# A change to a kernel

A Trainium2 kernel in raw Bass. Each change is traced through the code before it is run; then its result is given, and at the end why.

## The inputs

From the reference program:

~~~python
D_MODEL = 4096
BATCH = 1
SEQ = 256
DEPTH = 1
HEAD_DIM = 128
Q_BLOCK = 128
SUPER_LEN = 1024
ROPE_THETA = 10000.0
NORM_EPS = 1e-6
SB_HEADS = 4
DSA_HEADS = 4
DSA_KV_HEADS = 1
DSA_IDX_HEADS = 4
DSA_IDX_DIM = 64
DSA_TOPK = 256
NSA_HEADS = 4
NSA_KV_HEADS = 1
NSA_CMP_LEN = 32
NSA_CMP_STRIDE = 16
NSA_SLC_LEN = 32
NSA_N_SEL = 8
NSA_WINDOW = 512
NSA_FORCED_SCORE = 1e4
DIL_PATTERNS = ((128, 1), (512, 4), (2048, 16))
DIL_GROUPS = len(DIL_PATTERNS)
DIL_HEADS_PER_GROUP = 2
DIL_MAX_WINDOW = max(w for w, _ in DIL_PATTERNS)
N_BRANCHES = 4
GATE_RANK = 256
PEER_HEADS = 8
PEER_N_KEYS = 64
PEER_EXPERTS = PEER_N_KEYS ** 2
PEER_KEY_DIM = 128
PEER_TOPK = 16
SB_W = SB_HEADS * HEAD_DIM
DSA_Q_W = DSA_HEADS * HEAD_DIM
DSA_KV_W = DSA_KV_HEADS * HEAD_DIM
DSA_IQ_W = DSA_IDX_HEADS * DSA_IDX_DIM
NSA_Q_W = NSA_HEADS * HEAD_DIM
NSA_KV_W = NSA_KV_HEADS * HEAD_DIM
DIL_Q_W = DIL_GROUPS * DIL_HEADS_PER_GROUP * HEAD_DIM
DIL_KV_W = DIL_HEADS_PER_GROUP * HEAD_DIM
def setup_inputs(seed: int = 0) -> dict:
    key = jax.random.key(seed)
    ks = jax.random.split(key, 16)
    def nrm(k, shape, scale):
        return jax.random.normal(k, shape, jnp.float32) * scale
    return {
        'x': nrm(ks[0], (BATCH, SEQ, D_MODEL), 1.0),
        'norm_mix': 1.0 + nrm(ks[1], (DEPTH, D_MODEL), 0.02),
        'w_in': nrm(ks[2], (DEPTH, D_MODEL, IN_WIDTH), D_MODEL ** -0.5),
        'qk_gain': 1.0 + nrm(ks[3], (DEPTH, N_QK_GAINS, HEAD_DIM), 0.02),
        'nsa_pe': nrm(ks[4], (DEPTH, 2, NSA_CMP_LEN, HEAD_DIM), 0.1),
        'nsa_w1': nrm(ks[5], (DEPTH, 2, NSA_CMP_LEN, HEAD_DIM, HEAD_DIM), (NSA_CMP_LEN * HEAD_DIM) ** -0.5),
        'nsa_w2': nrm(ks[6], (DEPTH, 2, HEAD_DIM, HEAD_DIM), HEAD_DIM ** -0.5),
        'gate_down': nrm(ks[7], (DEPTH, D_MODEL, GATE_RANK), D_MODEL ** -0.5),
        'gate_up': nrm(ks[8], (DEPTH, N_BRANCHES, GATE_RANK, D_MODEL), GATE_RANK ** -0.5),
        'w_branch': nrm(ks[9], (DEPTH, BRANCH_WIDTH, D_MODEL), SB_W ** -0.5),
        'w_out': nrm(ks[10], (DEPTH, D_MODEL, D_MODEL), D_MODEL ** -0.5),
        'norm_ffn': 1.0 + nrm(ks[11], (DEPTH, D_MODEL), 0.02),
        'peer_wq': nrm(ks[12], (DEPTH, D_MODEL, PEER_HEADS * PEER_KEY_DIM), D_MODEL ** -0.5),
        'peer_subkeys': nrm(ks[13], (DEPTH, PEER_HEADS, 2, PEER_N_KEYS, PEER_KEY_DIM // 2), (PEER_KEY_DIM // 2) ** -0.5),
        'peer_u': nrm(ks[14], (DEPTH, PEER_EXPERTS, D_MODEL), D_MODEL ** -0.5),
        'peer_v': nrm(ks[15], (DEPTH, PEER_EXPERTS, D_MODEL), (PEER_HEADS * PEER_TOPK) ** -0.5),
    }
def setup_inputs(seed=0):
    import zlib
    import numpy as np
    out = dict(_drawn_inputs(seed))
    spreads = {}
    factors = {'norm_mix': 3.2, 'qk_gain': 8.0, 'nsa_pe': 3.708, 'norm_ffn': 23.199}
    for name, (base, spread) in spreads.items():
        noise = np.random.default_rng([zlib.crc32(name.encode()), seed]).standard_normal(out[name].shape)
        drawn = base * np.exp(spread * noise) if base else spread * noise
        out[name] = __import__('jax').numpy.asarray(drawn.astype(out[name].dtype))
    for name, factor in factors.items():
        out[name] = (out[name] * factor).astype(out[name].dtype)
    return out
~~~

## The kernel

This version passes the check below. Parts that the changes do not touch are left out, as marked.

~~~python
from dataclasses import dataclass
import numpy as np
import concourse.bass as bass
from concourse import mybir
F32 = mybir.dt.float32
F32R = mybir.dt.float32r
BF16 = mybir.dt.bfloat16
U32 = mybir.dt.uint32
ALU = mybir.AluOpType
ACT = mybir.ActivationFunctionType
AX = mybir.AxisListType.X
P = 128
S = 256
NT = S // P
D = 4096
KT = D // P
HD = 128
# ... lines 18 to 22 left out
B_Q, B_K, B_KC, B_IQ, B_IK, B_IW, B_CG, B_VC, B_V = 0, 512, 640, 768, 1024, 1088, 1092, 1104, 1232
C_Q, C_VS, C_VW = 1360, 2128, 2256
D_Q, D_V = 2384, 3408
Z_COL = 3664
A_Q, A_V = 3920, 4944
NCOL = 5456
NG1 = 11
# ... lines 30 to 32 left out
FIRST = NCOL - (NG1 - 1) * 512
def in_cols(g):
    return slice(max(FIRST + 512 * (g - 1), 0), FIRST + 512 * g)
def in_width(g):
    return 512 if g else FIRST
HEADS = {
# ... lines 39 to 42 left out
OUT_COL = {"b": B_Q, "c": C_Q, "d": D_Q, "a": A_Q}
RING = 4
LEAD = RING - 1
CPG = KT // 2
GRP = D // 512
MERGE = ("b", "c", "d", "a")
MIX_K = {"b": 4, "c": 4, "d": 2, "a": 4}
CH_MIX = NG1 * CPG
# ... lines 51 to 55 left out
CH_WQ = CH_OUT + GRP * CPG
CH_U = CH_WQ + 2 * CPG
# ... lines 58 to 75 left out
OUT_PAIRS = (Pair(0, CH_OUT, FAST[4:], 0), Pair(1, CH_OUT + 2 * CPG, FAST, 2))
V_PAIRS = (Pair(2, CH_V, FAST_LAST[5:], 8), Pair(3, CH_F, FAST_LAST, 10), Pair(4, CH_F + 2 * CPG, FAST_LAST, 17),
           Pair(5, CH_F + 4 * CPG, FAST_LAST, 24))
OUT_PLAIN = CH_OUT + 4 * CPG
# ... lines 80 to 98 left out
KB = 1024
NX2 = 24
HOT = 8
ROUNDS = S // HOT
B_READY, C_READY, D_READY, A_READY = 51, 83, 131, 179
# ... lines 104 to 113 stand in the diff
CMP_PART = (0, 1, 2, 3, 4, 5, 6, 7, 14, 15, 12, 13, 8, 9, 10, 11)
CMP_LOAD = {30: "a", 32: "b", 34: "c", 46: "d"}
CMP_SPLIT = [33 + 2 * k if k < 8 else 72 + 2 * (k - 8) for k in range(16)]
CMP_B = 66
CMP_HID = (69, 70, 83, 91)
CMP_OUT = 95
# ... lines 120 to 126 stand in the diff
CONST_AT = 22
WARM = 13
ROWS_AT, SQUARES_X, FIRST_OUT = (18, 20, 23, 25), (22, 24, 27, 29), 31
SQUARES_H = (CH_WQ + 5, CH_WQ + 8, CH_WQ + 10, CH_WQ + 13)
ROW_WIDTHS = ((0, 1, 16), (1, 2, 8), (3, 4, 4), (7, 8, 2), (15, 1, 1))
NPAIR = sum(n * w for _, n, w in ROW_WIDTHS)
# ... lines 133 to 149 left out
def raw_parts(m4):
    one, two = CPG // RING, CH_MIX // RING
    return m4 + 1 + (min(max(m4 + 1 - one, 0), two - one) if isinstance(m4, int) else two - one)
def chunk_width(s):
    return in_width(s // CPG) if s < CH_MIX else 512
def fast_count(pair, kp):
    return pair.first_t + pair.fast.index(kp)
# ... lines 157 to 160 left out
def build(nc, io):
    base = (nc.sbuf_base + 31) // 32 * 32
    XT0 = base
    RG0 = XT0 + 64 * KB
    MG0 = RG0 + 12 * RING * KB
    CN0 = MG0 + 32 * KB
    def at(name, shape, dt, off):
        return nc.alloc_sbuf_tensor_at(name, shape, dt, offset=off)
# ... lines 169 to 179 left out
    xt_raw = at("xt_raw", [P, KT, S], F32, MG0)
    rows = at("rows", [P, NT, D], F32, MG0)
    feat = {"c": at("feat_c", [P, 6, S], F32, MG0), "b": at("feat_b", [P, 7, S], F32, MG0 + 8 * KB),
            "d": at("feat_d", [P, 8, S], F32, MG0 + 8 * KB), "a": at("feat_a", [P, 8, S], F32, XT0),
            "i": at("idx_t", [P, 3, S], F32, MG0 + 16 * KB)}
    probs_of = [at(f"probs{h}", [P, 6, (h + 1) * P], F32, MG0 + 16 * KB) for h in range(NT)]
    probs_t = at("probs_t", [P, 2, 4, P], F32, MG0 + 22 * KB)
    sel_mask = at("sel_mask", [P, NT, S], F32, MG0 + 26 * KB)
    idx_tmp = at("idx_tmp", [P, S], F32, MG0 + 28 * KB)
    idx_sum = at("idx_sum", [P, S], F32, MG0 + 29 * KB)
    rope_tmp = at("rope_tmp", [P, 8 * HD], F32, MG0 + 28 * KB)
# ... lines 191 to 194 left out
    PJ0 = cursor[0]
    proj = const("proj", [P, NT, NCOL])
    row = NCOL * 4
    def over(name, shape, col):
        first = PJ0 + col * 4 // 512 * 512
        second = PJ0 + (row + col * 4 + (0 if col else 511)) // 512 * 512
        return at(name + "_hi", shape, F32R, first), at(name + "_lo", shape, F32R, second)
    warm = at("warm", [P, 5 * P], BF16, PJ0)
    ot = {b: over("ot_" + b, [P, NT, MIX_K[b], P], OUT_COL[b]) for b in MERGE}
    zt = over("zt", [P, NT, 2, P], D_Q + 512)
    tail0 = cursor[0]
    mix_rows = at("mix_rows", [P, 4, 4, NT, 32], F32, PJ0 + row)
    mix_blk = [at(f"mix_blk{i}", [P, 4, 256], F32, PJ0 + 4 * i * KB) for i in range(2)]
    mix_t = [at(f"mix_t{i}", [P, 4, 2, 2, NT, 32], F32, (PJ0 + row + 4 * KB, tail0 + 8 * KB)[i]) for i in range(2)]
    mix_d = [nc.dram_tensor(f"mix_blocks{i}", (4, 32, 4, 256), F32, kind="Internal").ap() for i in range(2)]
# ... lines 210 to 215 stand in the diff
    gains = const("gains", [P, 8, HD])
    cmp_mask = const("cmp_mask", [P, NT, NCMP])
    pe_t = const("pe_t", [P, 2, 32])
# ... lines 219 to 221 left out
    def cmp_at(i):
        if i >= 14:
            return PJ0 + (i - 14) * row + in_cols(4).start * 4
        return MG0 + 2 * KB * (i - (8 if 8 <= i < 12 else 1 if i >= 12 else 0))
# ... lines 226 to 229 left out
    cmp_pc = [at(f"cmp_pc{i}", [P, 3, 4, P], BF16, PJ0 + i // 4 * row + in_cols(5).start * 4 + i % 4 * 3 * KB)
              for i in range(8)]
    k_cmp = at("k_cmp", [NCMP, HD], F32, MG0 + 6 * KB)
    v_cmp = at("v_cmp", [NCMP, HD], F32, MG0 + 6 * KB + 512)
    k_sq = at("k_sq", [NCMP, HD], F32, MG0 + 7 * KB)
    kt_cmp = at("kt_cmp", [P, NCMP], F32, MG0 + 7 * KB + 512)
    stick_z = [at(f"stick_z{u}", [P, 2, STICK_W], F32, XT0 + (8 + 12 * u) * KB) for u in range(2)]
    stick_e = [at(f"stick_e{u}", [P, 2, STICK_W], F32, XT0 + (12 + 12 * u) * KB) for u in range(2)]
    stick_l = [at(f"stick_l{u}", [P, 2, STICK_W], F32, XT0 + (16 + 12 * u) * KB) for u in range(2)]
    strict = at("strict", [P, STICK_W], F32, XT0 + 32 * KB)
    tri = at("tri", [P, 2, P], F32, XT0 + 34 * KB)
    x2_hi = at("x2_hi", [P, NX2, S], F32R, PJ0)
    x2_lo = at("x2_lo", [P, NX2, S], F32R, PJ0 + NX2 * KB)
    x3_hi = at("x3_hi", [P, KT - NX2, S], F32R, XT0 + 40 * KB)
    x3_lo = at("x3_lo", [P, KT - NX2, S], F32R, XT0 + 48 * KB)
    cursor[0] = PJ0 + 2 * NX2 * KB
# ... lines 246 to 300 left out
    assert 4 * NF <= 28 and PJ0 + 56 * KB <= nc.sbuf_usable_end
    used = [0]
    def piece(n, parts=P):
        used[0] += n
        return small[0:parts, used[0] - n:used[0]]
    rstd_x, ms_x, ms_h, rstd_h = piece(2), piece(4), piece(4), piece(2)
    head_ms = {(b, h): piece(8) for b in "bcd" for h in range(NT)}
    head_rstd = {(b, h): piece(8) for b in "bcd" for h in range(NT)}
# ... lines 309 to 314 left out
    def sems(*names):
        return [nc.alloc_semaphore(n) for n in names]
    raw_loaded = sems(*(f"raw_loaded{i}" for i in range(RING)))
    hi_ready, lo_ready, chunk_used = sems("hi_ready", "lo_ready", "chunk_used")
# ... lines 319 to 327 left out
    stick_loaded, subkeys_loaded, iotas_loaded, stored = sems(
        "stick_loaded", "subkeys_loaded", "iotas_loaded", "stored")
    xt_hi_done, xt_lo_done = sems("xt_hi_done", "xt_lo_done")
# ... lines 331 to 336 stand in the diff
    probs_ready, probs_turned, probs_copied = sems("probs_ready", "probs_turned", "probs_copied")
    pv_done, out_hi_done, out_lo_done = sems("pv_done", "out_hi_done", "out_lo_done")
    cmp_blocks, cmp_hidden, cmp_act, cmp_out = sems("cmp_blocks", "cmp_hidden", "cmp_act", "cmp_out")
    cmp_square, cmp_rstd, cmp_normed, cmp_turned, cmp_ready = sems(
        "cmp_square", "cmp_rstd", "cmp_normed", "cmp_turned", "cmp_ready")
# ... lines 342 to 378 left out
    def s_tiles(pair, kp):
        q = FAST_LAST.index(kp)
        if pair in V_PAIRS:
            return [(s_hi[:, i, q, :], s_lo[:, i, q, :]) for i in range(4)]
        g, q = q // 4, q % 4
# ... lines 384 to 389 stand in the diff
        return tile.rearrange("p (h a j) -> p h a j", h=NT, a=4)
    def h_tile(k):
# ... lines 392 to 398 left out
    def evacuated(eng, group):
        eng.wait_ge(bank_free[group % 2], group // 2 + 1)
        if group:
            eng.wait_ge(bank_free[(group - 1) % 2], (group - 1) // 2 + 1)
# ... lines 403 to 413 left out
    MIX_STORE = {mix_end("a", n) + LEAD + 5 + i: (n, (2 * i, 2 * i + 1)) for n in range(GRP) for i in range(2)}
    MIX_LOAD = {mix_end("a", n) + LEAD + 8: n for n in range(GRP)}
    MIX_HI = {mix_end("a", n) + LEAD + 8: n for n in range(GRP)}
    ROW_END = {n: CH_OUT + {0: 2 * CPG, 1: 2 * CPG + 20, 2: 4 * CPG, 3: 4 * CPG + 10}.get(n, (n + 1) * CPG)
# ... lines 418 to 420 left out
    for n in range(GRP):
        for j in range(2):
            at_slot = {NX2 // 4: CH_WQ + LEAD, GRP - 1: CH_WQ + 11}.get(n, ROW_END[n] + LEAD + 9)
# ... lines 424 to 430 left out
    with nc.Block() as block:
        @block.sync
        def _(sp):
# ... lines 434 to 490 left out
            first, last = min(MIX_STORE) // RING * RING, -(-(max(MIX_LOAD) + 1) // RING) * RING
            stream(CH_MIX, first)
            last = max(last, OUT_PLAIN)
# ... lines 494 to 508 left out
            for i, (h, c0, c1) in enumerate(((0, 0, 512), (1, 0, 512), (0, 512, 1024), (1, 512, 768), (1, 768, 1024))):
                sp.wait_ge(block_free, 4 * (PAIRS - 1) + i + 1)
                sp.dma_start(io["out"][:, h, first + c0:first + c1],
                             h_rows[:, h, first + c0:first + c1]).then_inc(last_stored, 16)
            sp.wait_ge(last_stored, 16 * 5)
        @block.tensor
        def _(pe):
            def products(parity, chunk, slot, lhs, k0, width, first, last):
# ... lines 517 to 530 left out
                mm.then_inc(chunk_used, 1)
            def first_products(chunk, slot, width):
# ... lines 533 to 548 left out
                mm.then_inc(chunk_used, 1)
# ... lines 550 to 553 left out
            def branch_products(chunk, slot, lhs, k0, first, last, before):
# ... lines 555 to 557 left out
                for h in range(NT):
                    if first and h == 0 and before:
                        pe.wait_ge(term_half, before)
                    elif first:
                        bank(0, (GN_MIX + 1) // 2 + before)
# ... lines 563 to 569 left out
                    for j in range(2):
                        mm = pe.matmul(o, lhs(k0 + j, h)[0], wl[j], start=False, stop=last and j == 1)
                    if last and h == 0:
                        mm.then_inc(branch_half, 1)
                mm.then_inc(chunk_used, 1)
# ... lines 575 to 584 left out
                    pe.wait_ge(bank_free[parity], uses)
            def turn(n):
                s, b, br, blocks = TURNS[n]
# ... lines 588 to 605 stand in the diff
                        if (br, blk) == ("i", 2):
                            pe.transpose(o, proj[:, h, B_IK - 64:B_IK + 64], ident[:])
                            o, c, w = o[0:64], B_IK, 64
                        elif br == "i":
                            c, w = B_IQ + P * blk, P
                        else:
                            c, w = OUT_COL[br] + blk * HD if (br, blk) != ("b", 6) else B_VC, HD
# ... lines 613 to 620 stand in the diff
                                          proj[:, h, Z_COL + b * P:Z_COL + (b + 1) * P], ident[:])
                mm.then_inc(z_turned, 1)
            def index_scores(h):
                pe.wait_ge(turned_copied, 3)
                if h:
                    pe.wait_ge(index_read, h)
                q, nk = feat["i"], (h + 1) * P
# ... lines 628 to 630 left out
                                   q[half, i // 2, tile_rows(h)], q[half, 2, 0:nk], start=True, stop=True)
                mm.then_inc(index_ready, 1)
            def cmp_hidden_part(q):
# ... lines 634 to 640 stand in the diff
                    pe.matmul(cmp_sums(w), cmp_zero[:], cmp_bp[:, w, 0:2].rearrange("p l b n -> p (l b n)")[:, 0:5 * NCMP],
                              start=True, stop=False)
                for k in range(4 * q, 4 * q + 4):
# ... lines 644 to 659 left out
            def scores(i):
                br, h, part = PASSES[i]
                if i:
# ... lines 663 to 670 stand in the diff
                elif br == "c":
                    pe.wait_ge(cmp_ready, 1)
                    key = (kt_cmp[:], f[:, 4, :], f[:, 5, :])[part]
# ... lines 674 to 678 left out
                for r, (q, key) in enumerate(pairs):
                    mm = pe.matmul(side[:, r // 2, (r % 2) * S:(r % 2) * S + nk], f[:, q, tile_rows(h)],
                                   key[:, 0:nk], start=True, stop=True)
                mm.then_inc(scores_ready, 1)
            def turn_probs(i):
                br, h, part = PASSES[i]
# ... lines 685 to 692 left out
            def weigh_values(i):
                br, h, part = PASSES[i]
                pe.wait_ge(probs_copied, i + 1)
                if first_part(br, part):
# ... lines 697 to 704 stand in the diff
                    for hs in range(2):
                        for s in range(h + 1):
                            mm = pe.matmul(side[:, 3, hs * P:(hs + 1) * P],
                                           proj[:, s, D_V + hs * HD:D_V + (hs + 1) * HD],
                                           probs_t[:, s, hs, :], start=(s == 0), stop=(s == h))
                else:
                    col = {("b", 0): B_V, ("c", 1): C_VS, ("c", 2): C_VW}[br, part]
                    for s in range(h + 1):
                        mm = pe.matmul(side[:, 3, :], proj[:, s, col:col + HD], probs_t[:, s, :, :],
# ... lines 714 to 722 stand in the diff
                                       feat["a"][:, 4 + 2 * u + r, tile_rows(s)], feat["a"][:, 2 * u + r, s * P:S],
                                       start=True, stop=True)
                mm.then_inc(stick_scores, 1)
# ... lines 726 to 737 left out
            def stick_values(u):
                pe.wait_ge(stick_weights, u + 1)
                for r in range(2):
                    for s in range(2):
                        col = A_V + (2 * u + r) * HD
                        mm = pe.matmul(side[:, 2 * u, r * S + s * P:(r + 1) * S], proj[:, s, col:col + HD],
                                       stick_e[u][:, r, s * S:S + s * P], start=(s == 0), stop=(s == 1))
                mm.then_inc(stick_out, 1)
            def turn_queries(n):
                evacuated(pe, GN_WQ + n // 2)
                pe.wait_ge(xt_lo_done, 2 * KT)
                for r in range(2):
                    for h in range(NT):
                        mm = pe.transpose(side[:, n, r * S + h * P:r * S + (h + 1) * P],
                                          peer_q[:, h, (2 * n + r) * HD:(2 * n + r + 1) * HD], ident[:])
# ... lines 753 to 828 left out
            for s in range(CH_MIX, CH_OUT):
                b, n, j = mix_place(s)
                before = MERGE.index(b) * GRP + n
# ... lines 832 to 836 left out
                else:
                    if n == 0 and j == 1:
                        pe.wait_ge(out_lo_done, {"b": 2, "c": 4, "d": 6, "a": 6}[b])
# ... lines 840 to 854 left out
            def fast_products(pair, kp):
                n, a = fast_count(pair, kp), place(pair, kp, 0)
                first, last, opens = kp == pair.fast[0], kp == pair.fast[-1], kp == 0
# ... lines 858 to 879 left out
                def by_lo(i):
# ... lines 881 to 883 left out
                    if i:
                        mm.then_inc(chunk_used, 1)
# ... lines 886 to 927 left out
            def plain_products(pair, kp, i):
                s = place(pair, kp, i)
                slot, last, opened = s % RING, kp == CPG - 1, pair.fast[0] == 0
# ... lines 931 to 960 left out
                mm.then_inc(chunk_used, 1)
# ... lines 962 to 982 left out
        def _(act):
# ... lines 984 to 986 left out
            def hi(chunk, slot, width, m4):
                act.wait_ge(raw_loaded[slot], raw_parts(m4) * 16)
                if not (isinstance(chunk, int) and chunk < RING):
                    act.wait_ge(chunk_used, chunk - (RING - 1))
                nc.scalar.activation(w_hi[:, slot, 0:width], w_raw[:, slot, 0:width], ACT.Copy).then_inc(hi_ready, 1)
            def squares(i, ms):
# ... lines 993 to 996 left out
                else:
                    evacuated(act, GN_WQ - 1)
# ... lines 999 to 1003 left out
            def evacuate_in(g):
                act.wait_ge(chunk_used, g * CPG + CPG)
                act.wait_ge(rstd_ready, 1)
                if g == 4:
# ... lines 1008 to 1013 stand in the diff
                e.then_inc(bank_free[g % 2], 1)
            def copy_turned(n):
                _, b, br, blocks = TURNS[n]
                act.wait_ge(turned, n + 1)
                if br == "b":
# ... lines 1019 to 1024 stand in the diff
                    .then_inc(z_hi_done, 1)
            def nsa_gates():
                evacuated(act, 2)
                act.wait_ge(attn_loaded, 96)
                nc.scalar.activation(nsa_gate.rearrange("p (a b) -> p a b", b=12), proj[:, :, B_CG:B_CG + 12],
                                     ACT.Sigmoid).then_inc(nsa_gate_ready, 1)
            def load_cmp(n):
# ... lines 1032 to 1035 left out
                for first, parts in {"a": ((0, 4),), "b": ((4, 4),), "c": ((12, 2), (14, 1), (15, 1)), "d": ((8, 4),)}[n]:
                    l0 = 4 * (first % 8)
                    act.dma_start(cmp_in[first][:], io["cmp_w1"][first // 8][:, l0:l0 + 4 * parts, :])\
                        .then_inc(cmp_loaded[n], 16)
            def cmp_first(k):
# ... lines 1041 to 1044 left out
                nc.scalar.activation(flat(cmp_pc[k % 8][:, 0]), flat(cmp_raw[part]), ACT.Copy).then_inc(cmp_p1, 1)
            def cmp_next(k):
                act.wait_ge(cmp_r1, k + 1)
                nc.scalar.activation(flat(cmp_pc[k % 8][:, 1]), flat(cmp_raw[CMP_PART[k]]), ACT.Copy)\
# ... lines 1049 to 1052 left out
            def exponentials(i):
                br, h, part = PASSES[i]
# ... lines 1055 to 1062 left out
            def copy_probs(i):
                br, h, part = PASSES[i]
                heads = 2 if br == "d" else 4
# ... lines 1066 to 1075 left out
                e.then_inc(probs_copied, 1)
# ... lines 1077 to 1101 left out
            def gates(s, b, n):
                before = MERGE.index(b) * GRP + n
                act.wait_ge(chunk_used, s - LEAD + 1)
                if before >= 2:
                    act.wait_ge(gate_used, before - 1)
# ... lines 1107 to 1109 left out
            def mix_hi(n):
                act.wait_ge(mix_moved[n % 2], 16 * (n // 2 + 1))
                for j in range(2):
                    k = 4 * n + 2 * j
                    nc.scalar.activation(
                        xt_hi[:, k:k + 2, :].rearrange("p k (h a j) -> p k h a j", h=NT, a=4),
                        mix_t[n % 2][:, :, j].rearrange("p a k h j -> p k h a j"), ACT.Copy).then_inc(xt_hi_done, 1)
            def h_hi(q):
                n, k = (q - KT // 2) // 2, 2 * (q - KT // 2)
                act.wait_ge(row_moved, 16 * (n + 1))
                if k >= NX2:
                    act.wait_ge(chunk_used, CH_WQ)
# ... lines 1122 to 1160 left out
            def queries(n):
                gn = GN_WQ + n
                act.wait_ge(rstd_ready, 2)
                act.wait_ge(chunk_used, CH_WQ + (n + 1) * CPG)
# ... lines 1165 to 1172 left out
            def copy_keys(n):
                act.wait_ge(key_scores, n + 1)
                for h in range(NT):
                    nc.scalar.activation(key_s[:, h, 4 * n:4 * n + 4].rearrange("p r i c -> p i r c"),
                                         side[:, 2 * n:2 * n + 2, h * S:(h + 1) * S]
                                         .rearrange("p i (r c) -> p i r c", c=64), ACT.Copy).then_inc(act_copied, 1)
# ... lines 1179 to 1182 left out
            def put_act(g):
                act.wait_ge(chunk_used, CH_U + (g + 1) * CPG)
# ... lines 1185 to 1191 left out
            def put_gates(n):
# ... lines 1193 to 1195 left out
                nc.scalar.activation(put_into(n), put_part(n, 0), ACT.Copy)\
                    .then_inc(gates_hi, 1)
            def wmat_hi_part(q):
                act.wait_ge(wmat_ready, q + 1)
                nc.scalar.activation(flat(xt_hi[:, 2 * q:2 * q + 2, :]), flat(wmat[:, 2 * q:2 * q + 2, :]), ACT.Copy)\
                    .then_inc(wmat_hi, 1)
            def between(s):
                for half in range(2):
                    if s - half in ROWS_AT:
                        i = ROWS_AT.index(s - half)
# ... lines 1206 to 1208 left out
                for at_slots, ms in ((SQUARES_X, ms_x), (SQUARES_H, ms_h)):
                    if s in at_slots:
                        squares(at_slots.index(s), ms)
                if s == FIRST_OUT:
                    evacuate_in(0)
                if s % CPG == LEAD and 2 <= s // CPG <= NG1:
                    evacuate_in(s // CPG - 1)
# ... lines 1216 to 1221 stand in the diff
                    nsa_gates()
                if s in CMP_LOAD:
                    load_cmp(CMP_LOAD[s])
                if s in CMP_SPLIT:
                    cmp_first(CMP_SPLIT.index(s))
                if s - 3 in CMP_SPLIT:
                    cmp_next(CMP_SPLIT.index(s - 3))
                if s == CMP_HID[-1] + LEAD + 1:
                    cmp_gelu()
                for i, at_slot in enumerate(PASS_AT):
                    if s == at_slot + 4:
                        exponentials(i)
                    if s == at_slot + 8:
                        copy_probs(i)
                    if s == at_slot + 10 and last_part(PASSES[i][0], PASSES[i][2]):
                        out_hi(i)
                if s in STICK_ABS:
                    stick_scale(STICK_ABS.index(s))
                if s in STICK_EXPS:
                    stick_exps(STICK_EXPS.index(s))
                if s in STICK_EXP:
                    stick_soft_exp(STICK_EXP.index(s))
                if s in STICK_LN:
                    stick_soft_ln(STICK_LN.index(s))
                if s in STICK_HI:
                    stick_out_hi(STICK_HI.index(s))
# ... lines 1248 to 1283 left out
            def t_hi_part(pair, kp):
                n = fast_count(pair, kp)
                raw, hi_tile, _ = t_tiles[pair in OUT_PAIRS]
                if n:
                    act.wait_ge(t_used, n)
                for d in range(2):
                    act.wait_ge(t_made, 2 * n + d + 1)
                    nc.scalar.activation(flat(hi_tile[:, d]), flat(raw[:, d]), ACT.Copy).then_inc(t_hi_done, 1)
            def hi_half(chunk, slot):
                act.wait_ge(raw_loaded[slot], raw_parts(chunk // RING) * 16)
                act.wait_ge(chunk_used, chunk - (RING - 1))
                nc.scalar.activation(w_hi[:, slot, 512:1024], w_raw[:, slot, 512:1024], ACT.Copy).then_inc(hi_ready, 1)
            def s_hi_part(i):
                act.wait_ge(s_made, 3)
                act.wait_ge(wmat_lo, NF)
                nc.scalar.activation(s_hi[:, 2 * i:2 * i + 2].rearrange("p i q t -> p (i q t)"),
                                     s_raw[:, 2 * i:2 * i + 2].rearrange("p i q t -> p (i q t)"),
                                     ACT.Copy).then_inc(s_hi_done, 1)
            def out_s_hi_part(g):
                act.wait_ge(s_made, g + 1)
                for i in range(2):
                    nc.scalar.activation(out_s_hi[g][:, 2 * i:2 * i + 2],
                                         out_s_raw[:, 2 * i:2 * i + 2, 0:4 - 2 * g, :], ACT.Copy).then_inc(s_hi_done, 1)
# ... lines 1307 to 1331 left out
        def _(dve):
# ... lines 1333 to 1340 left out
            def norm_piece(br, i):
                c0, roped_n, normed, spans = HEADS[br]
# ... lines 1343 to 1345 left out
                heads = proj[:, h, c0:c0 + normed * HD].rearrange("p (a b) -> p a b", b=HD)
# ... lines 1347 to 1364 left out
                else:
                    tmp = rope_tmp[:, 0:roped_n * HD].rearrange("p (a b) -> p a b", b=HD)
                    if i % 2 == 0:
                        if h:
                            dve.wait_ge(heads_ready, n)
# ... lines 1370 to 1372 left out
                    else:
                        both = proj[:, h, c0:c0 + roped_n * HD].rearrange("p (a b) -> p a b", b=64)
                        cos = rope[:, 0, h, :].unsqueeze(1).broadcast_to([P, 2 * roped_n, 64])
                        then(nc.vector.tensor_tensor(both, both, cos, ALU.mult))
                        nc.vector.tensor_tensor(roped, roped, tmp, ALU.add).then_inc(heads_ready, 1)
                        dve.wait_ge(heads_ready, n + 1)
            def read_index(h):
# ... lines 1380 to 1382 left out
                for i in range(4):
                    src = side[:, i % 2, (i // 2) * S:(i // 2) * S + nk]
                    then(nc.vector.tensor_scalar(one if i else total, src, 0.0, proj[:, h, B_IW + i:B_IW + i + 1],
# ... lines 1386 to 1390 left out
            def select(h, last):
                nk = (h + 1) * P
                total, one = idx_sum[:, 0:nk], idx_tmp[:, 0:nk]
                for _ in range(2):
                    then(nc.vector.max(top8, total))
                    then(nc.vector.match_replace(total, top8, total, TAKEN))
# ... lines 1397 to 1402 stand in the diff
                    src = feat["b"][:, 5 + w, :].rearrange("p (n l) -> p l n", l=16)
                    for a in range(2):
# ... lines 1405 to 1438 left out
            def cmp_copy():
                dve.wait_ge(cmp_turned, 1)
                nc.vector.tensor_copy(v_cmp[:], side[0:NCMP, 2, 256:384])
                nc.vector.tensor_copy(kt_cmp[:], side[:, 2, 64:64 + NCMP]).then_inc(cmp_ready, 1)
            def mask_scores(i):
# ... lines 1444 to 1446 left out
                heads = 2 if br == "d" else 4
                dve.wait_ge(scores_ready, i + 1)
# ... lines 1449 to 1470 left out
            def normalise(i):
# ... lines 1472 to 1474 left out
                heads = 2 if br == "d" else 4
# ... lines 1476 to 1494 left out
            def out_lo(i):
# ... lines 1496 to 1498 left out
                nc.vector.tensor_tensor(flat(ot[br][1][:, h]), side[:, 3, 0:MIX_K[br] * P],
                                        flat(ot[br][0][:, h]).bitcast(F32), ALU.subtract).then_inc(out_lo_done, 1)
# ... lines 1501 to 1531 left out
            def merge(s, b, n):
                before = MERGE.index(b) * GRP + n
                if before == 0:
                    dve.wait_ge(pv_done, len(PASSES))
                dve.wait_ge(bank_free[1], GN_MIX // 2 + before + 1)
                for h in range(NT):
                    if h == 0:
                        dve.wait_ge(branch_half, before + 1)
                    else:
                        dve.wait_ge(chunk_used, s - LEAD + 1)
# ... lines 1542 to 1544 left out
                dve.wait_ge(bank_free[0], (GN_MIX + 1) // 2 + before + 1)
# ... lines 1546 to 1594 left out
            def add_rows(g, ch0, parity, rows=rows):
                dve.wait_ge(chunk_used, g * CPG + (ch0 + CPG))
# ... lines 1597 to 1613 left out
            def pair_grid(h, r0):
                v = key_v[:, h, r0:r0 + UNITS]
                c0 = 0
# ... lines 1617 to 1634 left out
            def row_table():
# ... lines 1636 to 1639 left out
                c0 = 0
# ... lines 1641 to 1757 left out
            def wmat_lo_part(q):
                dve.wait_ge(wmat_hi, q + 1)
                if q == 4:
                    dve.wait_ge(chunk_used, CH_V)
# ... lines 1762 to 1765 left out
                    .then_inc(wmat_lo, 1)
            def between(s):
                for br, at_slot in NORM_AT.items():
# ... lines 1769 to 1774 stand in the diff
                    if at_slot < s <= at_slot + 4:
                        select(h, s == at_slot + 4)
                if s == CMP_B:
# ... lines 1778 to 1780 left out
                if s - 1 in CMP_SPLIT:
                    cmp_rest(CMP_SPLIT.index(s - 1))
                if s - 4 in CMP_SPLIT:
                    cmp_last(CMP_SPLIT.index(s - 4))
# ... lines 1785 to 1792 left out
                if s == Z_TURN + LEAD + 1:
                    z_lo()
                for i, at_slot in enumerate(PASS_AT):
                    if s == at_slot + 3:
                        mask_scores(i)
                    if s == at_slot + 6:
                        normalise(i)
                    if s == at_slot + 11 and last_part(PASSES[i][0], PASSES[i][2]):
                        out_lo(i)
                if s in STICK_MASK:
                    stick_mask(STICK_MASK.index(s))
# ... lines 1804 to 1819 left out
                n, at_slot = divmod(s - CH_U - CPG, CPG)
# ... lines 1821 to 1950 left out
            def add_block(pair, i, h):
                if h == 0:
                    dve.wait_ge(half_done, 2 * pair.order + i + 1)
                else:
                    dve.wait_ge(chunk_used, place(pair, CPG - 1, i) + 1)
# ... lines 1956 to 2004 left out
            for pair in V_PAIRS[1:]:
                before = V_PAIRS[pair.order - 3]
# ... lines 2007 to 2021 left out
            last = V_PAIRS[-1]
            dve.wait_ge(pure_free, last.order + 1)
            dve.wait_ge(chunk_used, CH_END - 2)
            c = block_rows_of(last, 1, 1)
            then(nc.vector.tensor_tensor(c, acc[:, pair_bank(last, 1), 1, :], c, ALU.add))
            end_of_pair(last, 0)
            add_block(last, 1, 0)
            for side_n in range(2):
                if side_n == 0:
                    dve.wait_ge(left_done, 1)
                else:
                    dve.wait_ge(chunk_used, CH_END)
                cols = slice(side_n * 256, side_n * 256 + 256)
                c = block_rows_of(last, 1, 1)[:, cols]
                nc.vector.tensor_tensor(c, side[:, side_n, 0:256], c, ALU.add).then_inc(block_free, 1)
        @block.gpsimd
        def _(pool):
            then = chain(pool, pool_chain)
            def rsqrt_mean(out, total, n, parts=P):
                w = out.shape[1]
                then(nc.gpsimd.tensor_scalar(out, total, 1.0 / n, EPS, ALU.mult, ALU.add))
                return nc.gpsimd.tensor_tensor(out, out, half_exp[0:parts, 0:w], ALU.pow)
# ... lines 2044 to 2047 left out
                rsqrt_mean(rstd, rstd, D).then_inc(rstd_ready, 1)
            def branch_rstd(br):
                for h in range(NT):
# ... lines 2051 to 2067 stand in the diff
                pool.wait_ge(mix_moved[i], 16 * (GRP // 2))
            for n in range(GRP):
                pool.wait_ge(chunk_used, CH_OUT + 2 + 12 * n)
# ... lines 2071 to 2074 left out
            pool.wait_ge(chunk_used, CH_WQ)
            pool.dma_start(subkeys[:], io["subkeys"]).then_inc(subkeys_loaded, 16)
            row_rstd(rstd_h, ms_h, 8)
            evacuated(pool, GN_WQ - 1)
            for h in range(NT):
                pool.wait_ge(chunk_used, CH_WQ + CPG * (h + 1))
                pool.dma_start(io["h"][:, h, :], rows[:, h, :]).then_inc(h_stored, 16)
            pool.wait_ge(chunk_used, CH_V)
            pool.wait_ge(h_stored, 32)
            for q in range(4):
                pool.wait_ge(chunk_used, CH_V + 5 * q)
# ... lines 2086 to 2097 left out
def kernel(x, norm_mix, w_in, qk_gain, nsa_pe, nsa_w1, nsa_w2, gate_down, gate_up, w_branch, w_out,
# ... lines 2099 to 2114 left out
    parts = []
    for b in (1, 2, 3, 0):
        gu, w = tiles(arr["gate_up"][0, b], 512), tiles(wb[b], 512)
        parts.append(np.concatenate([gu, w], axis=1).reshape(-1, P, 1024))
# ... lines 2119 to 2170 left out
~~~

## The check

Each version is built for the chip and then run in the instruction-level simulator with its race detector on. The run must end, and the outputs must be finite and agree with the reference within bounds. A version can fail by a data race, a semaphore race, a deadlock, NaN or inf, wrong values, a read of memory that it has not written, or a refusal by the build. The simulator fills memory that was never written with NaN and refuses most reads of bytes that still belong to an earlier tile.

## Change 1, to the kernel above

~~~diff
--- before.py
+++ after.py
@@ -104,10 +104,8 @@
 NORM_AT = {"b": 52, "c": 91, "d": 132}
 NORM_STEP = {"b": 1, "c": 2, "d": 2}
 TURNS = [(52, 0, "i", (0,)), (53, 1, "i", (1,)), (54, 2, "i", (2,)),
-         (61, 2, "b", (5, 6)), (62, 3, "b", (0, 1)), (64, 2, "b", (2, 3)), (65, 3, "b", (4,)),
-         (104, 3, "c", (0, 1)), (106, 2, "c", (2, 3)), (107, 3, "c", (4, 5)),
-         (144, 2, "d", (0, 1)), (146, 2, "d", (2, 3)), (148, 2, "d", (4, 5)), (150, 2, "d", (6, 7)),
-         (182, 0, "a", (0, 1)), (183, 1, "a", (2, 3)), (184, 2, "a", (4, 5)), (185, 3, "a", (6, 7))]
+         (61, 2, "b", (5, 6)), (62, 3, "b", (0, 1)), (64, 2, "b", (2, 3)), (65, 3, "b", (4,))]
+BLOCKED = {"c": (106, 113, 6, 1), "d": (147, 155, 8, 2), "a": (182, 189, 8, 1)}
 Z_TURN = 152
 INDEX_AT = (57, 64)
 INDEX_READ = (61, 70)
@@ -120,7 +118,7 @@
 PASSES = [("b", 0, 0), ("b", 1, 0),
           ("c", 0, 1), ("c", 0, 2), ("c", 0, 0), ("c", 1, 1), ("c", 1, 2), ("c", 1, 0),
           ("d", 0, 0), ("d", 1, 0)]
-PASS_AT = (75, 82, 110, 117, 124, 131, 138, 145, 157, 165)
+PASS_AT = (75, 82, 115, 122, 129, 136, 143, 150, 161, 169)
 STICK_Z, STICK_SUM, STICK_V = (189, 205), (201, 218), (213, 225)
 STICK_ABS, STICK_EXP, STICK_LN, STICK_EXPS, STICK_HI = (192, 208), (195, 210), (198, 213), (210, 222), (216, 228)
 STICK_MASK, STICK_ARG, STICK_W_AT, STICK_LO = (200, 215), (204, 221), (212, 224), (218, 229)
@@ -210,6 +208,14 @@
     causal = const("causal", [P, NT, S])
     cmp_bp = at("cmp_bp", [P, 2, 32, 3, NCMP], BF16, cursor[0])
     cmp_zero = at("cmp_zero", [P, P], BF16, cursor[0] + 2 * 32 * 3 * NCMP * 2)
+    head_blk, head_in, head_d = {}, {}, {}
+    for b, to in (("c", [MG0 + 8 * KB]), ("d", [PJ0 + i * row + in_cols(9).start * 4 for i in range(2)]),
+                  ("a", [XT0 + 40 * KB])):
+        _, _, heads, parts = BLOCKED[b]
+        n = heads // parts
+        head_blk[b] = [at(f"head_blk_{b}{i}", [P, 4, n, NT, 32], F32, to[i]) for i in range(parts)]
+        head_in[b] = [at(f"head_in_{b}{i}", [P, 4, n * NT, 32], F32, to[i]) for i in range(parts)]
+        head_d[b] = nc.dram_tensor("head_blocks_" + b, (parts, 4, 32, 4, n * 64), F32, kind="Internal").ap()
     dil = const("dil", [P, NT, 3, S])
     gate = at("gate", [P, 2, NT, 512], F32, tail0)
     rope = const("rope", [P, 3, NT, 64])
@@ -331,6 +337,8 @@
     squares_done, rstd_ready, half_ready = sems("squares_done", "rstd_ready", "half_ready")
     head_ms_done, head_rstd_done, heads_ready = sems("head_ms_done", "head_rstd_done", "heads_ready")
     turned, turned_copied = sems("turned", "turned_copied")
+    head_blocked, head_stored, head_moved, head_copied = sems(
+        "head_blocked", "head_stored", "head_moved", "head_copied")
     z_turned, z_hi_done, z_lo_done = sems("z_turned", "z_hi_done", "z_lo_done")
     index_ready, index_read, nsa_gate_ready = sems("index_ready", "index_read", "nsa_gate_ready")
     scores_ready, row_max_ready, exp_ready = sems("scores_ready", "row_max_ready", "exp_ready")
@@ -384,6 +392,8 @@
         return [(out_s_hi[g][:, i, q, :], out_s_lo[g][:, i, q, :]) for i in range(4)]
     def tile_rows(h):
         return slice(h * P, (h + 1) * P)
+    def head_parts(br):
+        return sum(BLOCKED[b][3] for b in list(BLOCKED)[:list(BLOCKED).index(br) + 1])
     def flat(ap):
         return ap.rearrange("p a b -> p (a b)")
     def by_block(tile):
@@ -588,18 +598,11 @@
                 if br == "i":
                     pe.wait_ge(ident_loaded, 32)
                     evacuated(pe, 2)
-                elif br == "a":
-                    evacuated(pe, NG1 - 1)
-                    pe.wait_ge(probs_copied, len(PASSES))
-                    pe.wait_ge(out_lo_done, 6)
-                else:
-                    pe.wait_ge(heads_ready, "bcd".index(br) * NT + NT)
+                else:
+                    pe.wait_ge(heads_ready, NT)
                 before = [m for m in range(n) if TURNS[m][1] == b]
                 if before:
                     pe.wait_ge(turned_copied, before[-1] + 1)
-                if br == "c":
-                    pe.wait_ge(cmp_ready, 1)
-                    pe.wait_ge(out_lo_done, 2)
                 for i, blk in enumerate(blocks):
                     for h in range(NT):
                         o = side[:, b, i * S + h * P:i * S + (h + 1) * P]
@@ -613,8 +616,8 @@
                         mm = pe.transpose(o, proj[:, h, c:c + w], ident[:])
                 mm.then_inc(turned, 1)
             def turn_z():
-                last = max(n for n, t in enumerate(TURNS) if t[0] < Z_TURN)
-                pe.wait_ge(turned_copied, last + 1)
+                pe.wait_ge(cmp_ready, 1)
+                evacuated(pe, (Z_COL + 2 * P - FIRST - 1) // 512 + 1)
                 for h in range(NT):
                     for b in range(2):
                         mm = pe.transpose(side[:, 2, (2 * h + b) * P:(2 * h + b + 1) * P],
@@ -634,7 +637,7 @@
                 if q == 0:
                     pe.wait_ge(zero_ready, 1)
                     pe.wait_ge(cmp_blocks, 1)
-                    pe.wait_ge(turned_copied, 7)
+                    pe.wait_ge(turned_copied, len(TURNS))
                 pe.wait_ge(cmp_split, 4 * q + 4)
                 if q % 2 == 0:
                     w = q // 2
@@ -663,8 +666,10 @@
                     pe.wait_ge(probs_copied, i)
                 else:
                     pe.wait_ge(index_read, 2)
-                need = {"b": 7, "c": 10, "d": 14}[br]
-                pe.wait_ge(turned_copied, need)
+                if br == "b":
+                    pe.wait_ge(turned_copied, len(TURNS))
+                else:
+                    pe.wait_ge(head_copied, head_parts(br))
                 f = feat[br]
                 if br == "b":
                     pairs = [(r, f[:, 4, :]) for r in range(4)]
@@ -697,8 +702,6 @@
                     done = sum(last_part(p[0], p[2]) for p in PASSES[:i])
                     if done:
                         pe.wait_ge(out_lo_done, done)
-                    if br == "c":
-                        pe.wait_ge(turned_copied, 10)
                 if (br, part) == ("c", 0):
                     mm = pe.matmul(side[:, 3, :], v_cmp[:], probs_t[0:NCMP, 0, :, :], start=False, stop=True)
                 elif br == "d":
@@ -714,9 +717,12 @@
                                        start=(s == 0 and first_part(br, part)), stop=(s == h and last_part(br, part)))
                 mm.then_inc(pv_done, 1)
             def stick_z_scores(u):
-                pe.wait_ge(turned_copied, len(TURNS))
+                pe.wait_ge(head_copied, head_parts("a"))
                 if u:
                     pe.wait_ge(stick_arg, 1)
+                else:
+                    pe.wait_ge(probs_copied, len(PASSES))
+                    pe.wait_ge(out_lo_done, 6)
                 for r in range(2):
                     for s in range(2):
                         mm = pe.matmul(side[:, 2 * u + r, s * S:S + s * P],
@@ -1008,6 +1014,8 @@
                     act.wait_ge(cmp_split, 10)
                 if g == 5:
                     act.wait_ge(cmp_hidden, 4)
+                if g == 9:
+                    act.wait_ge(head_copied, head_parts("d"))
                 for h in range(NT):
                     e = nc.scalar.activation(proj[:, h, in_cols(g)], acc[:, g % 2, h, 0:in_width(g)],
                                              ACT.Copy, scale=rstd_x[:, h:h + 1])
@@ -1019,6 +1027,16 @@
                     act.wait_ge(cmp_split, 8)
                 nc.scalar.activation(flat(feat[br][:, blocks[0]:blocks[-1] + 1, :]), side[:, b, 0:len(blocks) * S],
                                      ACT.Copy).then_inc(turned_copied, 1)
+            def copy_heads(br):
+                _, _, heads, parts = BLOCKED[br]
+                n = heads // parts
+                for i in range(parts):
+                    act.wait_ge(head_moved, 16 * head_parts(br))
+                    if br == "c":
+                        act.wait_ge(cmp_ready, 1)
+                    nc.scalar.activation(
+                        feat[br][:, i * n:(i + 1) * n, :].rearrange("p k (h a t) -> p (k h) a t", h=NT, a=4),
+                        head_in[br][i][:].rearrange("p a x t -> p x a t"), ACT.Copy).then_inc(head_copied, 1)
             def z_hi():
                 act.wait_ge(z_turned, 1)
                 nc.scalar.activation(zt[0][:].rearrange("p a b c -> p (a b c)"), side[:, 2, :], ACT.Copy)\
@@ -1216,6 +1234,9 @@
                 for n, t in enumerate(TURNS):
                     if s == t[0] + LEAD:
                         copy_turned(n)
+                for br, (_, at_slot, _, _) in BLOCKED.items():
+                    if s == at_slot:
+                        copy_heads(br)
                 if s == Z_TURN + LEAD:
                     z_hi()
                 if s == B_READY + 2:
@@ -1397,6 +1418,21 @@
                 if last:
                     then(nc.vector.tensor_scalar(one, total, -2e38, NEG, ALU.is_gt, ALU.mult))
                     then(nc.vector.tensor_tensor(sel_mask[:, h, 0:nk], one, causal[:, h, 0:nk], ALU.min))
+            def block_heads(br):
+                _, _, heads, parts = BLOCKED[br]
+                n = heads // parts
+                if br == "c":
+                    dve.wait_ge(scores_ready, 2)
+                if br == "a":
+                    evacuated(dve, NG1 - 1)
+                    dve.wait_ge(chunk_used, CH_MIX)
+                for i in range(parts):
+                    for h in range(NT):
+                        c0 = OUT_COL[br] + i * n * HD
+                        e = nc.vector.transpose(
+                            head_blk[br][i][:, :, :, h, :].rearrange("p b k t -> p k b t"),
+                            proj[:, h, c0:c0 + n * HD].rearrange("p (k b j) -> p k b j", b=4, j=32))
+                    e.then_inc(head_blocked, 1)
             def compressed_blocks():
                 dve.wait_ge(turned_copied, 4)
                 for w in range(2):
@@ -1769,6 +1805,9 @@
                     i = s - at_slot
                     if 0 <= i < 8 * NORM_STEP[br] and i % NORM_STEP[br] == 0:
                         norm_piece(br, i // NORM_STEP[br])
+                for br, (at_slot, _, _, _) in BLOCKED.items():
+                    if s == at_slot:
+                        block_heads(br)
                 for h, at_slot in enumerate(INDEX_READ):
                     if s == at_slot:
                         read_index(h)
@@ -2051,17 +2090,35 @@
                     pool.wait_ge(head_ms_done, "bcd".index(br) * NT + h + 1)
                     n = HEADS[br][2]
                     rsqrt_mean(head_rstd[br, h][:, 0:n], head_ms[br, h][:, 0:n], HD).then_inc(head_rstd_done, 1)
+            def move_heads(br):
+                parts = BLOCKED[br][3]
+                before = head_parts(br) - parts
+                if before:
+                    pool.wait_ge(head_moved, 16 * before)
+                for i in range(parts):
+                    pool.wait_ge(head_blocked, before + i + 1)
+                    for a in range(4):
+                        pool.dma_start(head_d[br][i][:, :, a].rearrange("b j x -> j b x"),
+                                       head_blk[br][i][32 * a:32 * a + 32].rearrange("j b k h t -> j b (k h t)"))\
+                            .then_inc(head_stored, 16)
+                pool.wait_ge(head_stored, 64 * (before + parts))
+                for i in range(parts):
+                    pool.dma_start(head_in[br][i][:].rearrange("p a x t -> p (a x t)"),
+                                   head_d[br][i].rearrange("b j a x -> (b j) (a x)")).then_inc(head_moved, 16)
             pool.wait_ge(half_ready, 1)
             row_rstd(rstd_x, ms_x, 4)
             branch_rstd("b")
             branch_rstd("c")
             pool.wait_ge(cmp_square, 1)
             rsqrt_mean(k_rstd, k_ms, HD, NCMP).then_inc(cmp_rstd, 1)
+            move_heads("c")
             branch_rstd("d")
+            move_heads("d")
             pool.wait_ge(chunk_used, CH_MIX)
             for s in range(NT):
                 pool.dma_start(strict[:, s * S:S + s * P], io["strict"][:, s, s * P:S]).then_inc(stick_loaded, 16)
             pool.dma_start(tri[:], io["tri"]).then_inc(stick_loaded, 16)
+            move_heads("a")
             pool.wait_ge(gate_used, len(MERGE) * GRP)
             pool.dma_start(iotas[:], io["iotas"]).then_inc(iotas_loaded, 16)
             for i in range(2):
~~~

### Trace

1. Hunks in order.
- TURNS keeps three "i" and four "b" entries. BLOCKED lists (block slot, copy slot, heads, parts) for c, d and a.
- PASS_AT moves the c passes by 5 and the d passes by 4.
- head_blk and head_in share addresses: MG0+8KB (c), two spots in proj (d), XT0+40KB (a). head_d is DRAM.
- There are four new semaphores and a head_parts helper.
- turn loses its c, d and a waits. turn_z, cmp_hidden_part, scores, weigh_values and stick_z_scores change waits (side banks 0 to 3).
- ACT gains a g == 9 wait and copy_heads. DVE gains block_heads. Pool gains move_heads three times.

2. Index map. `nc.vector.transpose` works on 32x32 blocks, as the Trainium skill's Vector engine page says, so head_blk[32a+j, b, k, h, t] = proj[32a+t, h, head k, column 32b+j].
- The store for a writes head_d[b, j, a, (k h t)] from 32 partitions, shape [32, 4, n*64] on both sides.
- The load views DRAM as (b j) by (a x), 128 by 4*n*64, which matches head_in flattened.
- Partition 32b+j is the feature. copy_heads reads [p, x=(k h), a, t] and writes feat[p, k, h*128+32a+t].
- On feat, k steps 256 and h steps 128, so they merge. This is the transposed head, token 32a+t of half h. The map is right.

3. Operands. Transpose and ACT operands have a partition dim and three free dims. The DMA's SBUF side takes partitions from dim 0 only. Transposes are SBUF to SBUF in fp32. The skill states no dtype limit for the DVE transpose, so that residue stays open.

4. Columns: c takes 1360..2128, d takes 2384..3408, a takes 3920..4944; these end at C_VS, D_V and A_V. Sizes are 6 KiB for c, 4 KiB per part for d, 8 KiB for a.

5. Semaphore counts. head_parts gives c 1, d 3, a 4.
- c: head_blocked 1, four stores make 64, wait 64, head_moved 16.
- d: head_blocked 2 and 3, stores reach 192, wait 64*(1+2) = 192, head_moved 48. copy_heads waits 48 before either part, so no partial DMA count is trusted.
- a: head_blocked 4, stores reach 256, head_moved 64.

`pool.wait_ge(head_moved, 16 * before)` orders each load batch after the previous one. Every DMA wait is for the full total.

6. Can a load overwrite head_blk while it is being stored? Same bytes, but `pool.wait_ge(head_stored, 64 * (before + parts))` precedes every load. It also orders the DRAM read after its write.

7. Region c, MG0+8..14KB, lies over feat_b blocks 0 to 5. Block 4 and the queries are read by b scores; `dve.wait_ge(scores_ready, 2)` covers both passes. Block 5 is read by compressed_blocks at slot 66, on DVE itself, before the DVE wait that ends the last norm_piece, which covers it. The last norm_piece is at 91+14 = 105 and ends in `dve.wait_ge(heads_ready, n + 1)`. Only the last transpose increments head_blocked; DVE is strict FIFO, so the earlier ones precede it.

8. feat_c, MG0..6KB, lies over the cmp_in tiles. The old PE wait on cmp_ready has gone from turn, but copy_heads has `act.wait_ge(cmp_ready, 1)`. k_cmp and kt_cmp begin at 6 KB, outside it.

9. Region d. FIRST = 5456-5120 = 336, in_cols(9).start = 4432, byte 17728. Plus 4096 gives 21824, exactly one row, so it spans groups 9 and 10. Does an evacuation overwrite it? Group 9 is evacuated at slot 163 after `act.wait_ge(head_copied, head_parts("d"))`, that is 3; group 10 follows on ACT. Group 8 ends at column 4432, clear of it.

Earlier tenants are cmp_pc tiles 2, 3, 6 and 7, whose bytes reach 21824. Evacuating g == 5 waits `cmp_hidden, 4`, and DVE's d norm consumes groups evacuated after that, so block_heads d at 147 is ordered behind it. The d norm ends at 146.

10. What replaces proj bytes after the d read? zt_hi starts at byte 11264 (columns 2816..3328, row 0); zt_lo starts at column 2864 in row 1, over d heads. In ACT's between(155), copy_heads stands before z_hi and waits head_moved, which implies head_blocked 3, so all reads are over. z_lo's body is left out, but it runs on DVE at 156, after 147. ot_c_lo spans columns 1328..2352 of row 1, below 2384, so it does not touch d.

11. feat_d, MG0+8..16KB, covers head_in_c, read by ACT at 113 before ACT writes at 155. d scores at 161 wait head_copied 3. c scores at 115 wait head_copied 1, set at 113.

12. Region a, XT0+40..48KB, was xt storage for the projection. block_heads a has `dve.wait_ge(chunk_used, CH_MIX)`, 176, so PE has finished, and `evacuated(dve, NG1 - 1)` covers groups 9 and 10. feat_a at XT0..8KB inherits the same order through head_moved. strict and tri end at 35 KB, stick tiles at 32 KB, so nothing printed overlaps until x3. Lines 246 to 300 are left out.

13. PSUM. turn_z writes bank 2. With c and d turns gone, the printed reader is cmp_copy on side[:, 2], released by cmp_ready, which PE awaits. The Z columns end at 3920: (3920-336-1)//512+1 = 7, the group that holds 3664..3920. turn_probs' body is left out, so its bank is not seen.

stick_z_scores(0) inherits `probs_copied, len(PASSES)` and `out_lo_done, 6`, freeing banks 0, 1 and 3. z_lo on bank 2 precedes the d out_lo on DVE. weigh_values c writes bank 3 after out_lo_done 2; with no c turns there, the dropped turned_copied 10 has nothing left to guard.

14. Other removed waits. PE's reads of D_V, C_VS and A_V values need evacuation. head_copied is incremented by ACT after those evacuations (131, 83 and 179), and ACT is strict FIFO. compressed_blocks still wants 4 and index_scores 3, both within the seven turns.

15. Deadlock? ACT at 113, 155 and 189 waits for DVE work of 106, 147 and 182 plus Pool DMAs. ACT's hi(155) itself waits chunk_used 152, so DVE has passed slot 147. block_heads a needs the group 10 evacuation at ACT slot 179, before 189. Pool runs branch_rstd c, cmp_rstd, move c, branch_rstd d, move d, the stick loads, then move a, in the order their producers come. PE at 189 waits for ACT's copy at 189, which needs only chunks already used. The second d pass ends at out_lo slot 180, still ahead of stick_z at 189. Merge's wait for ten pv_done is met by a pass begun at 169 whose probabilities are copied at 177; PE's slot for it is left out.

16. Weighing. No fault was found. The riskiest access is head_blk_d inside proj columns 4432..5456, closed by `act.wait_ge(head_copied, head_parts("d"))` before evacuation 9. What remains open is the unseen fp32 transpose rule and the hidden slot dispatch. The forecast is that the version passes.

Verdict before the run: it passes the check (chance of passing: 85 in 100).

### Result

The version passed the check. It also gave the right result on a Trainium2 chip.

## Why change 1 passed

A near version failed with a semaphore race:

~~~text
SemaphoreRace: Activation (I-13313) waits for semaphore $168 head_moved >= 32, which can be met by Pool (I-19700) (incremented it to 32) and also by Pool (I-19701) (incremented it to 48): on hardware the wait may pass after either.
~~~

From that version to this one:

~~~diff
--- before.py
+++ after.py
@@ -1032,5 +1032,5 @@
                 n = heads // parts
                 for i in range(parts):
-                    act.wait_ge(head_moved, 16 * (head_parts(br) - parts + i + 1))
+                    act.wait_ge(head_moved, 16 * head_parts(br))
                     if br == "c":
                         act.wait_ge(cmp_ready, 1)
~~~

The weak place is the pair of d loads. `move_heads("d")` issues both without a wait between them, and each adds 16 to `head_moved`, which stands at 16 after c. `copy_heads` waits `16 * head_parts(br)`, which is 16*3 = 48 for either part of d. That needs all increments of both loads, so the order in which they land does not matter.

The near version waited `16 * (head_parts(br) - parts + i + 1)`: 32 for part 0 and 48 for part 1. The message names that 32 and two Pool instructions, likely the two d loads, either of which may meet it. For c and a, with one part each, the two formulas agree (16 and 64).

The deciding rule is in the message and in the Trainium skill's DMA page: a completion is up to 16 separate engine increments, so with two DMAs in flight on one semaphore a partial total does not show that either has landed. Part 0 could have read `head_in_d0` before its data arrived; no chip run of that version is shown.

Between branches, `pool.wait_ge(head_moved, 16 * before)` stops a later load from filling an earlier wait.

The trace in hindsight. The forecast was right. Step 5 decided it: "copy_heads waits 48 before either part, so no partial DMA count is trusted" is exactly what the near version lacked. Its counts recompute: `head_moved` 16, 48, 64 and `head_stored` 64, 192, 256. Step 9's 17728 + 4096 = 21824 and step 10's columns 2816, 2864 and 1328 to 2352 also hold.

The check and the chip run settle step 3's doubt: this fp32 transpose was accepted and gave right values. Steps 8, 10, 12, 13 and 15 leaned on left-out lines (the `cmp_in` tiles, the body of `z_lo`, the xt layout and `STICK_W`, `turn_probs`, slot dispatch); the pass is consistent with them. Step 16 named another access as riskiest, though step 5 had closed this one.

To carry over. When a change puts several DMAs in flight on one semaphore, work out each wait's value beside the count before the batch: a consumer should wait for the whole batch's total, and the next batch should be held until that total is reached or until the consumer's wait has passed.
